# A change to a kernel

A Trainium2 kernel in Tile. Each change is traced through the code before it is run; then its result is given, and at the end why.

## The inputs

From the reference program:

~~~python
D_MODEL = 1024
BATCH = 1
SEQ = 256
DEPTH = 2
CTX_LEN = 256
GRID_W = 64
FN_GROUPS = 4
FN_GROUP_DIM = 128
FN_WIDTH = FN_GROUPS * FN_GROUP_DIM
DA_HEADS = 4
DA_HEAD_DIM = 64
DA_V_DIM = 2 * DA_HEAD_DIM
DA_QK_WIDTH = DA_HEADS * 2 * DA_HEAD_DIM
DA_V_WIDTH = DA_HEADS * DA_V_DIM
DA_Q_BLOCK = 128
NA_HEADS = 8
NA_HEAD_DIM = 64
NA_WIDTH = NA_HEADS * NA_HEAD_DIM
NA_ROWS = 8
NA_COLS = 16
NA_Q_BLOCK_W = 16
NA_K_BLOCK_W = 32
ROPE_THETA = 10000.0
ROPE_AXIS_DIM = DA_HEAD_DIM // 2
N_BRANCH = 3
PROJ_SPLITS = (
    FN_WIDTH,
    FN_WIDTH + DA_QK_WIDTH,
    FN_WIDTH + 2 * DA_QK_WIDTH,
    FN_WIDTH + 2 * DA_QK_WIDTH + DA_V_WIDTH,
    FN_WIDTH + 2 * DA_QK_WIDTH + DA_V_WIDTH + NA_WIDTH,
    FN_WIDTH + 2 * DA_QK_WIDTH + DA_V_WIDTH + 2 * NA_WIDTH,
    FN_WIDTH + 2 * DA_QK_WIDTH + DA_V_WIDTH + 3 * NA_WIDTH,
)
PROJ_WIDTH = PROJ_SPLITS[-1] + N_BRANCH * D_MODEL
D_FF = 2816
CONV_W = 3
N_MOD = 6
NORM_EPS = 1e-6
SUBLN_EPS = 1e-5
NEG_INF = -1e30
def setup_inputs(seed=0):
    out = dict(first_inputs(seed))
    for name, value in second_inputs(seed + 1).items():
        if name != "x":
            out[name + "_2"] = value
    return out
def setup_inputs(seed=0):
    import zlib
    import numpy as np
    out = dict(_drawn_inputs(seed))
    spreads = {}
    factors = {'g_mix': 8.0,
     'g_ffn': 5.57,
     'b_gate': 8.0,
     'lam': 3.034,
     'subln_g': 8.0,
     'rpb': 8.0,
     'conv_b': 5.706,
     'ffn1_norm_2': 4.843,
     'mix_norm_2': 3.89,
     'ffn2_norm_2': 6.025,
     'kv_norm_2': 8.0,
     'nsa_k_norm_2': 8.0,
     'cmp_pos_k_2': 8.0,
     'cmp_pos_v_2': 24.592,
     'nsa_q_norm_2': 8.0}
    for name, (base, spread) in spreads.items():
        noise = np.random.default_rng([zlib.crc32(name.encode()), seed]).standard_normal(out[name].shape)
        drawn = base * np.exp(spread * noise) if base else spread * noise
        out[name] = __import__('jax').numpy.asarray(drawn.astype(out[name].dtype))
    for name, factor in factors.items():
        out[name] = (out[name] * factor).astype(out[name].dtype)
    return out
~~~

## The kernel

This version passes the check below. Parts that the changes do not touch are left out, as marked.

~~~python
import math
from contextlib import ExitStack, contextmanager
import numpy as np
import concourse.bass as bass
from concourse import mybir
F32 = mybir.dt.float32
R32 = mybir.dt.float32r
AF = mybir.ActivationFunctionType
ALU = mybir.AluOpType
AX = mybir.AxisListType
PSUM = bass.MemoryType.PSUM
D = 1024
NT = 256
DFF = 2816
NF = DFF // 128
KD = D // 128
NEG = -1e30
# ... lines 18 to 21 left out
def _consts():
    c = {}
    p = np.arange(128)
    ident = np.eye(128, dtype=np.float32)
    tri_sb = np.where(p[:, None] >= p[None, :], np.float32(NEG), np.float32(0))
    tri_at = np.where(p[None, :] > p[:, None], np.float32(NEG), np.float32(0))
# ... lines 28 to 36 stand in the diff
    b2 = np.concatenate([np.cos(b), -np.sin(b)], 1) / 16
    b2 = b2.reshape(2, 128, 512).transpose(1, 0, 2).reshape(128, 1024)
    c["k_dft"] = np.concatenate([cs, b2], 1).astype(np.float32)
    t = np.arange(NT)
    d = p % 64
    axis, half, f = d // 32, (d // 16) % 2, d % 16
    inv = np.float32(10000.0) ** (-np.arange(16, dtype=np.float32) / 16)
    pos = np.where(axis[:, None] == 0, (t // 64)[None, :], (t % 64)[None, :]).astype(np.float32)
    ang = pos * inv[f][:, None]
    sgn = np.where(half == 0, -1.0, 1.0).astype(np.float32)[:, None]
    inv2 = np.power(np.float32(500000.0), -np.arange(0, 16, 2, dtype=np.float32) / 16)
    rot = d < 16
    ang2 = t[None, :].astype(np.float32) * inv2[d % 8][:, None]
    sgn2 = np.where(d < 8, -1.0, 1.0).astype(np.float32)[:, None]
    cos2 = np.where(rot[:, None], np.cos(ang2), np.float32(1))
    sin2 = np.where(rot[:, None], np.sin(ang2) * sgn2, np.float32(0))
    c["k_rope"] = np.concatenate([np.cos(ang), np.sin(ang) * sgn], 1).astype(np.float32)
    c["k_rope2"] = np.concatenate([cos2, sin2], 1).astype(np.float32)
# ... lines 55 to 58 left out
    na = np.where(ok, np.float32(0), np.float32(NEG))
    ce = np.arange(16) * 16 + 31
    tt = p[:, None, None] + 128 * np.arange(2)[None, :, None]
    cm = np.where(((ce[None, None, :] <= tt) & (np.arange(16) < 15)[None, None, :]) | (tt < 31),
                  np.float32(0), np.float32(NEG)).reshape(128, 32)
    av = (tt[:, :, 0] >= 31).astype(np.float32)
    blkpos = (np.arange(128) % 15) * 16 + 31
    ang3 = blkpos[:, None].astype(np.float32) * inv2[None, :]
    c["k_small"] = np.concatenate([na, cm, av, np.cos(ang3), np.sin(ang3)], 1).astype(np.float32)
    return {n: np.ascontiguousarray(v, dtype=np.float32) for n, v in c.items()}
# ... lines 69 to 81 left out
def _pack_vec(I):
    vec = np.zeros((128, NV), np.float32)
    vec2 = np.zeros((128, NV2), np.float32)
    def put(n, a):
        o, w = VOFF[n]
        (vec2 if n in dict(_VEC2) else vec)[:, o:o + w] = a
    for n in ("b_ada", "g_mix", "g_ffn", "b_gate", "conv_w", "conv_b", "g_final", "ffn1_norm_2",
              "mix_norm_2", "ffn2_norm_2", "kv_norm_2", "subln_g", "c", "c_ctx"):
        put(n, I[n].reshape(-1, 128).T)
    put("qn", np.tile(I["nsa_q_norm_2"].reshape(64), 2)[:, None])
    put("kn", np.tile(I["nsa_k_norm_2"][1:], (1, 2)).T)
    put("pos_k", I["cmp_pos_k_2"].reshape(16, 128).T)
    put("pos_v", I["cmp_pos_v_2"].reshape(16, 128).T)
# ... lines 95 to 98 left out
    put("w2v", np.concatenate([w2v, w2v], 2).reshape(128, 256))
    return vec, vec2
def _pack_stream(I, order):
    out = np.zeros((NCH, CH, 128, 128), np.float32)
# ... lines 103 to 117 left out
def _arrays(I, order):
    A = dict(_consts())
    A["vec"], A["vec2"] = _pack_vec(I)
    x = np.stack([I["x"].reshape(NT, D), I["ctx"].reshape(NT, D)])
    A["xt"] = np.ascontiguousarray(x.reshape(2, NT, KD, 128).transpose(0, 3, 2, 1))
    A["wada"] = np.ascontiguousarray(
        I["w_ada"].reshape(2, KD, 128, 3, 2, 1024).transpose(0, 3, 1, 4, 2, 5)).reshape(96, 128, 1024)
    w1 = np.stack([I["cmp_k_w1_2"], I["cmp_v_w1_2"]]).reshape(2, 4, 4, 128, 256)
    A["cw1"] = np.ascontiguousarray(w1.transpose(0, 1, 3, 2, 4)).reshape(8, 128, 1024)
    r = I["rpb"][:, :, ::-1, ::-1].reshape(2, 8 * 465)
# ... lines 128 to 134 stand in the diff
class _Stop(Exception):
    pass
class Builder:
    def __init__(self, nc, tc, A, out, dbg=None):
        self.nc, self.tc, self.A, self.out, self.dbg = nc, tc, A, out, dbg
        self.order = []
# ... lines 141 to 148 left out
    def pool(self, name, bufs=1, space=None):
        stop = None
        kw = {} if space is None else dict(space=space)
        with self.tc.tile_pool(name=name, bufs=bufs, **kw) as p:
# ... lines 153 to 161 left out
    def ps(self, tag):
        return self.psp.tile([128, 512], F32, tag=tag, name="ps_" + tag, bufs=self.psb[tag])
    def wt(self):
# ... lines 165 to 167 left out
        if i % CH == 0:
            self.raw = self.rawp.tile([128, CH, 128], F32, tag="raw", name="raw")
            nc.sync.dma_start(self.raw, self.A["wst"][i // CH].rearrange("p (c n) -> p c n", n=128))
# ... lines 171 to 177 left out
    def mm3(self, out, sh, sl, mh, ml, start, stop):
        mm = self.nc.tensor.matmul
        mm(out, sh, mh, start=start, stop=False)
        mm(out, sh, ml, start=False, stop=False)
        mm(out, sl, mh, start=False, stop=stop)
    def fm(self, spec, xh, xl, cols, tag="mm"):
# ... lines 184 to 186 left out
        ps = self.ps(tag)
        n = cols.stop - cols.start
        for k in range(kn):
            h, l, s = self.wt()
            self.mm3(ps[:, :n], h[:, s], l[:, s], xh[:, k, cols], xl[:, k, cols], k == 0, k == kn - 1)
        return ps
    def tm(self, spec, xh, xl, ntb, tags=("mm", "mm", "s", "s")):
# ... lines 194 to 196 left out
        mm = self.nc.tensor.matmul
        for k in range(kn):
# ... lines 199 to 201 left out
            for t in range(ntb):
                ah, al = xh[:, k, t * 128:(t + 1) * 128], xl[:, k, t * 128:(t + 1) * 128]
                mm(pss[t], ah, wh, start=k == 0, stop=False)
                mm(pss[t], ah, wl, start=False, stop=False)
                mm(pss[t], al, wh, start=False, stop=k == kn - 1)
        return pss
    def split(self, src, h, l, eng=None):
        self.nc.scalar.copy(h, src)
        (eng or self.nc.vector).tensor_sub(l, src, h.bitcast(F32))
# ... lines 211 to 213 left out
    def rstd(self, acc, dim, eps, tag="t"):
        nc = self.nc
        n = acc.shape[-1] // 128
        ps = self.ps(tag)
# ... lines 218 to 221 left out
        nc.vector.tensor_scalar(m, ps[:, :n], 1.0 / dim, eps, op0=ALU.mult, op1=ALU.add)
        r = self.smp.tile([128, n], F32, tag="rs_r", name="rs_r", bufs=4)
        self.pow_half(r, m)
        return r
    def bcast(self, r, n, tag="t"):
        ps = self.ps(tag)
        for t in range(n):
            self.nc.tensor.matmul(ps[:, t * 128:(t + 1) * 128], r[:, t:t + 1].to_broadcast([128, 128]),
                                  self.ident, start=True, stop=True)
        return ps
    def acc_sq(self, acc, i, src, scale=1.0):
        nc = self.nc
        if i == 0:
            nc.scalar.activation(acc, src, AF.Square, scale=scale)
            return
        sq = self.smp.tile([128, NT], F32, tag="sq", name="sq", bufs=2)
        nc.scalar.activation(sq, src, AF.Square, scale=scale)
        eng = nc.gpsimd if i < 6 else nc.vector
        eng.tensor_add(acc, acc, sq)
    def newacc(self, tag):
        return self.smp.tile([128, NT], F32, tag="acc" + tag, name="acc", bufs=1)
# ... lines 243 to 256 left out
    def load_consts(self):
        nc, A = self.nc, self.A
# ... lines 259 to 262 left out
        self.ident, self.ones = [ksq[:, i * 128:(i + 1) * 128] for i in range(2)]
# ... lines 264 to 274 left out
    def gemv(self, l, g):
        nc = self.nc
        ps = self.ps("g")
        for k in range(KD):
            for hf in range(2):
                raw = self.rawp.tile([128, CH, 128], F32, tag="raw", name="raw")
                r2 = raw.rearrange("p c n -> p (c n)")
# ... lines 282 to 305 left out
        elif g == 1:
            gt = self.cst.tile([128, KD, 2], F32, name=f"gt{l}")
# ... lines 308 to 320 left out
            t = self.smp.tile([128, NT], F32, tag="sq", name="nm_t", bufs=2)
# ... lines 322 to 326 left out
    def first_block(self):
        nc, A = self.nc, self.A
# ... lines 329 to 391 left out
    def fourier(self, l, co, fah, fal):
        nc = self.nc
        ns = 2 if co else 1
        W = ns * NT
        with self.pool("fo") as fp:
            cf = fp.tile([128, 1280], F32, name="dft")
# ... lines 398 to 427 left out
        for t, ps in enumerate(pss):
            self.split(ps, vh[:, t], vl[:, t])
    def branch(self, l, b, wname, xh, xl, js, macc, co, mh=None, ml=None):
        nc = self.nc
        W = 512 if co else NT
        for j in js:
            pg = self.fm(("w_in", l, 0, KD, slice(3584 + b * 1024 + j * 128, 3584 + b * 1024 + (j + 1) * 128)),
                         self.ah, self.al, slice(0, W))
            T = self.smp.tile([128, W], F32, tag="br_t", name="br_t")
# ... lines 437 to 446 left out
    def mixer(self, l, co, accx, accc):
        nc = self.nc
        ns = 2 if co else 1
        W = ns * NT
# ... lines 451 to 487 left out
    def residual(self, ps, g, j, ns, accx, accc, post=None):
# ... lines 489 to 495 left out
    def att_tile(self, shape, dt, tag, bufs=1):
        return self.atp.tile(shape, dt, tag=tag, name=tag, bufs=bufs)
    def rope_mul(self, src, tab, mask, out, scale=None):
# ... lines 499 to 509 left out
    def da_head(self, l, co, h, vh, vl, dbh, dbl):
        nc = self.nc
        ns = 2 if co else 1
        W = ns * NT
        mask = [i ^ 16 for i in range(32)]
        qk = []
        for name, c0, w, sc in (("q", 512, W, 0.125), ("k", 1024, 512, None)):
            ps = self.fm(("w_in", l, 0, KD, slice(c0 + h * 128, c0 + (h + 1) * 128)), self.ah, self.al, slice(0, w))
            th = self.att_tile([128, 512], R32, name + "h", 2)
# ... lines 519 to 530 left out
        qh, ql, kh, kl = qk
        po = self.ps("o")
        for s in range(ns):
# ... lines 534 to 538 left out
            for t in range(2):
                qc = slice(s * NT + t * 128, s * NT + (t + 1) * 128)
                sm = self.att_tile([128, 8], F32, "da_sm", 2)
                P = []
                for m in range(2):
# ... lines 544 to 548 left out
                    nc.scalar.activation(p[:, :n], ps[:, :n], AF.Exp, bias=sm[:, m:m + 1],
                                         accum_out=sm[:, 2 + m:3 + m])
# ... lines 551 to 556 left out
                pt = self.ps("t")
# ... lines 558 to 567 left out
        sq = self.att_tile([128, 512], F32, "P", 3)
# ... lines 569 to 574 left out
    def na_pair(self, l, co, p, vh, vl, nch, ncl):
        nc = self.nc
        ns = 2 if co else 1
        W = ns * NT
        ps = self.fm(("w_in", l, 0, KD, slice(2048 + p * 128, 2048 + (p + 1) * 128)), self.ah, self.al, slice(0, W))
        qh = self.att_tile([128, 512], R32, "qh", 2)
        ql = self.att_tile([128, 512], R32, "ql", 2)
# ... lines 582 to 584 left out
        ps = self.fm(("w_in", l, 0, KD, slice(2560 + p * 128, 2560 + (p + 1) * 128)), self.ah, self.al, slice(0, 512))
        kh = self.att_tile([128, 512], R32, "kh", 2)
        kl = self.att_tile([128, 512], R32, "kl", 2)
        self.split(ps, kh, kl)
        for hh in range(2):
            h = 2 * p + hh
            rr = slice(64 * hh, 64 * hh + 64)
            bm = []
            rp = self.A["rpbf"]
            for qt in range(2):
# ... lines 595 to 602 left out
                nc.gpsimd.tensor_tensor(bm[qt].rearrange("p (a b) -> p a b", a=4),
                                        br[:, ::-1].rearrange("p (a b) -> p a b", a=4),
                                        self.small[:, None, 0:64].to_broadcast([128, 4, 64]), op=ALU.add)
            po = self.ps("o")
            for s in range(ns):
# ... lines 608 to 612 left out
                for t in range(2):
                    qc = slice(s * NT + t * 128, s * NT + (t + 1) * 128)
                    sm = self.att_tile([128, 8], F32, "da_sm", 2)
                    ps = self.ps("s")
                    self.mm3(ps[:, :n], qh[rr, qc], ql[rr, qc], kh[rr, k0:k0 + n], kl[rr, k0:k0 + n], True, True)
                    if s == 0:
                        nc.vector.tensor_add(ps[:, :NT], ps[:, :NT], bm[t])
                    nc.vector.tensor_reduce(sm[:, 0:1], ps[:, :n], axis=AX.X, op=ALU.max, negate=True)
                    P = self.att_tile([128, 512], F32, "P", 3)
                    nc.scalar.activation(P[:, :n], ps[:, :n], AF.Exp, bias=sm[:, 0:1], accum_out=sm[:, 1:2])
                    nc.vector.reciprocal(sm[:, 2:3], sm[:, 1:2])
                    nc.vector.tensor_scalar(P[:, :n], P[:, :n], sm[:, 2:3], None, op0=ALU.mult)
                    pt = self.ps("t")
                    for k in range(nk):
                        nc.tensor.transpose(pt[:, k * 128:(k + 1) * 128], P[:, k * 128:(k + 1) * 128], self.ident)
                    v = pt[:, :n].rearrange("p (k q) -> p k q", q=128)
                    self.split(v, wh[:, :nk, t * 128:(t + 1) * 128], wl[:, :nk, t * 128:(t + 1) * 128])
                for k in range(nk):
                    kt = k + k0 // 128
                    e = slice(p * 128, (p + 1) * 128)
                    self.mm3(po[:, s * NT:(s + 1) * NT], vh[:, kt, e], vl[:, kt, e], wh[:, k], wl[:, k],
                             k == 0, k == nk - 1)
            self.split(po[rr, :W], nch[rr, p, :W], ncl[rr, p, :W])
    def conv_ffn(self, l, co, accx, accc, post=None):
        nc = self.nc
        ns = 2 if co else 1
        W = ns * NT
        nh = NF // ns
        with self.pool("ff") as fp:
            for c in range(ns):
                gh = fp.tile([128, nh, W], R32, tag="gh", name="gh")
                gl = fp.tile([128, nh, W], R32, tag="gl", name="gl")
                for i in range(nh):
                    ab = []
                    for half in range(2):
                        f = half * NF + c * nh + i
                        ps = self.fm(("w_up", l, 0, KD, slice(f * 128, (f + 1) * 128)), self.ah, self.al, slice(0, W))
                        u = fp.tile([128, ns, NT], F32, tag="u" + "ab"[half], name="u", bufs=2)
                        pv = ps[:, :W].rearrange("p (s n) -> p s n", s=ns)
                        w = [self.vec("conv_w", (l * 3 + j) * 44 + f) for j in range(3)]
                        nc.scalar.activation(u, pv, AF.Identity, scale=w[1], bias=self.vec("conv_b", l * 44 + f))
                        nc.vector.scalar_tensor_tensor(u[:, :, 1:], pv[:, :, :-1], w[0], u[:, :, 1:],
                                                       op0=ALU.mult, op1=ALU.add)
                        nc.vector.scalar_tensor_tensor(u[:, :, :-1], pv[:, :, 1:], w[2], u[:, :, :-1],
                                                       op0=ALU.mult, op1=ALU.add)
# ... lines 658 to 660 left out
                    self.split(ab[0], gh[:, i], gl[:, i])
# ... lines 662 to 669 left out
    def prep(self, acc, targets):
        nc = self.nc
        def post(j):
            if acc is not None:
                self.acc_sq(acc, j, self.hx[:, j])
            for gcol, (oh, ol) in targets:
                g = gcol(j)
                nc.scalar.activation(oh[:, j], self.hx[:, j], AF.Identity, scale=g)
# ... lines 678 to 691 left out
        self.nc.scalar.copy(R, self.bcast(r, 2)[:, :NT])
        return R
    def gaincol(self, n, i=0):
        return lambda j: self.vec(n, i * 8 + j)
    def second_block(self, acc1, acc2):
        nc, A = self.nc, self.A
# ... lines 698 to 707 stand in the diff
                nc.tensor.matmul(ps[:, t:t + 1], acc2[:, t * 128:(t + 1) * 128], self.ones[:, 0:1],
                                 start=True, stop=True)
            m = self.smp.tile([128, 2], F32, tag="rs_m", name="rs_m")
            r12 = self.smp.tile([128, 2], F32, tag="rs_r", name="r12", bufs=4)
            nc.vector.tensor_mul(m, r1, r1)
            nc.vector.tensor_mul(m, m, ps[:, 0:2])
            nc.vector.tensor_scalar(m, m, 1.0 / D, 1e-6, op0=ALU.mult, op1=ALU.add)
# ... lines 715 to 738 left out
            self.rope2 = c2.tile([128, 2, NT], F32, name="rope2")
            nc.scalar.dma_start(self.rope2, A["k_rope2"].rearrange("p (c n) -> p c n", c=2))
# ... lines 741 to 751 left out
    def store(self, j):
        nc = self.nc
        ps = self.ps("t")
        for t in range(2):
            nc.tensor.transpose(ps[:, t * 128:(t + 1) * 128], self.hx[:, j, t * 128:(t + 1) * 128], self.ident)
        o = self.smp.tile([128, NT], F32, tag="sq", name="st", bufs=2)
# ... lines 758 to 760 left out
    def swiglu(self, name, l, O, R, post):
        nc = self.nc
        a = slice(0, NT)
        with self.pool("f2") as fp:
            gh = fp.tile([128, NF, NT], R32, name="g2h")
            gl = fp.tile([128, NF, NT], R32, name="g2l")
            for i in range(NF):
                u = []
                for half in range(2):
                    f = half * NF + i
                    ps = self.fm((name + "_w_in_2", l, 0, KD, slice(f * 128, (f + 1) * 128)), *O, a)
                    t = fp.tile([128, NT], F32, tag="u" + "ab"[half], name="u", bufs=2)
# ... lines 773 to 776 left out
                self.split(u[0], gh[:, i], gl[:, i])
            for j in range(KD):
                ps = self.fm((name + "_w_out_2", l, 0, NF, slice(j * 128, (j + 1) * 128)), gh, gl, a)
                nc.vector.scalar_tensor_tensor(self.hx[:, j], ps[:, a], 0.5, self.hx[:, j],
                                               op0=ALU.mult, op1=ALU.add)
# ... lines 782 to 787 left out
    def sb_mixer(self, O, r, R, post):
        nc = self.nc
        with self.pool("sb") as sp:
            T = lambda w, tag, dt=F32, bufs=2: sp.tile([128, w], dt, tag=tag, name=tag, bufs=bufs)
            vh = sp.tile([128, 2, D], R32, name="vh")
            vl = sp.tile([128, 2, D], R32, name="vl")
            oh = sp.tile([128, KD, NT], R32, name="oh")
            ol = sp.tile([128, KD, NT], R32, name="ol")
            for hf in range(2):
                c = slice(hf * 512, (hf + 1) * 512)
                pss = self.tm(("sb_w_qkv_2", 0, 0, KD, slice(2048 + hf * 512, 2048 + (hf + 1) * 512)), *O, 2)
                for t, ps in enumerate(pss):
                    ins = nc.scalar.activation(vh[:, t, c], ps, AF.Identity, scale=r[:, t:t + 1])
                    nc.vector.scalar_tensor_tensor(vl[:, t, c], ps, r[:, t:t + 1], vh[:, t, c].bitcast(F32),
# ... lines 802 to 808 stand in the diff
                                 *O, slice(0, NT))
                    f = T(NT, "f")
                    if i == 0:
                        nc.vector.scalar_tensor_tensor(f, ps[:, :NT], sc, R, op0=ALU.mult, op1=ALU.mult)
                    else:
                        nc.vector.tensor_mul(f, ps[:, :NT], R)
# ... lines 815 to 821 stand in the diff
                    z = self.ps("s")
                    self.mm3(z[:, 0:256], kh[rr, 0:128], kl[rr, 0:128], qh[rr], ql[rr], True, True)
                    self.mm3(z[:, 256:384], kh[rr, 128:256], kl[rr, 128:256], qh[rr, 128:256], ql[rr, 128:256],
                             True, True)
                    zm, a = T(384, "zm"), T(384, "a")
                    nc.vector.tensor_add(zm, z[:, :384], self.mask_sb)
                    nc.vector.scalar_tensor_tensor(a, zm, -1.0, zm, op0=ALU.mult, op1=ALU.max)
                    nc.scalar.activation(a, a, AF.Exp, scale=-1.0)
                    nc.scalar.activation(a, a, AF.Ln, bias=1.0)
                    nc.vector.scalar_tensor_tensor(a, zm, 0.0, a, op0=ALU.max, op1=ALU.add)
                    E = self.ps("tg"[hh])
                    nc.tensor.matmul(E[:, 0:256], self.suff, a[:, 0:256], start=True, stop=False)
                    nc.tensor.matmul(E[:, 128:256], self.ones, a[:, 256:384], start=False, stop=True)
                    nc.tensor.matmul(E[:, 256:384], self.suff, a[:, 256:384], start=True, stop=True)
                    nc.vector.tensor_sub(zm, zm, E[:, :384])
                    nc.scalar.activation(zm, zm, AF.Exp)
                    wh, wl = T(384, "wth", R32), T(384, "wtl", R32)
                    self.split(zm, wh, wl, nc.gpsimd)
                    e = slice(p * 128, (p + 1) * 128)
                    o = hh * 256
                    self.mm3(po[:, o:o + 256], vh[:, 0, e], vl[:, 0, e], wh[:, 0:256], wl[:, 0:256], True, False)
                    self.mm3(po[:, o + 128:o + 256], vh[:, 1, e], vl[:, 1, e], wh[:, 256:384], wl[:, 256:384],
                             False, True)
                for hh in range(2):
                    rr = slice(64 * hh, 64 * hh + 64)
                    self.split(po[rr, hh * 256:(hh + 1) * 256], oh[rr, p], ol[rr, p])
            self.out_proj("sb_w_out_2", oh, ol, post)
    def rope_part(self, src, out, T):
        nc = self.nc
        mask = [i ^ 8 if i < 16 else i for i in range(32)]
        sh, t1 = T(NT, "rp_s"), T(NT, "rp_1")
        nc.vector.stream_shuffle(sh, src, mask)
# ... lines 854 to 861 stand in the diff
        return ps
    def nsa_kv(self, O, r, R):
        nc = self.nc
        kp = self.kvp
        a = slice(0, NT)
        KKh = kp.tile([128, 4, 2, NT], R32, name="KKh")
        KKl = kp.tile([128, 4, 2, NT], R32, name="KKl")
# ... lines 869 to 876 stand in the diff
            T = lambda w, tag, dt=F32, bufs=2: tp.tile([128, w], dt, tag=tag, name=tag, bufs=bufs)
            v2 = T(448, "v2", bufs=1)
            nc.scalar.dma_start(v2, self.A["vec2"][:, 512:960])
            kn0, w2k, w2v = v2[:, 0:64], v2[:, 64:192], v2[:, 192:448]
            X2 = []
            for w in range(2):
                x2 = tp.tile([128, 5, NT], F32, name=f"x2{w}")
# ... lines 884 to 886 left out
                for q in range(2):
                    ps = unit(w * 256 + q * 128)
                    f = T(NT, "f")
# ... lines 890 to 892 left out
                        nc.scalar.copy(x2[0:64, 2 * q + hf], s)
                        nc.vector.tensor_copy(x2[64:128, 2 * q + hf, 0:255], s[:, 1:256])
            for b, i in ((0, 2), (1, 4)):
                for q in range(2):
                    ps = unit(i * 256 + q * 128)
# ... lines 898 to 904 stand in the diff
                    rb = T(256, "rb")
                    nc.vector.tensor_copy(rb.rearrange("p (a d) -> p a d", d=64),
                                          r4[:, :, None].to_broadcast([128, 4, 64]))
                    pr = self.ps("t")
                    for t in range(2):
                        c = slice(t * 128, (t + 1) * 128)
                        nc.tensor.matmul(pr[:, c], rb[:, c], self.ident, start=True, stop=True)
                    nc.vector.scalar_tensor_tensor(f, f, self.vec("kn", b), pr[:, a], op0=ALU.mult, op1=ALU.mult)
                    kr = T(NT, "sq")
                    self.rope_part(f, kr, T)
                    for hf in range(2):
                        s, o = slice(64 * hf, 64 * hf + 64), slice(64 - 64 * hf, 128 - 64 * hf)
                        g = 2 * q + hf
                        self.split(kr[s], KKh[s, g, b], KKl[s, g, b])
                        nc.scalar.copy(KKh[o, g, b], kr[s])
                        nc.vector.tensor_copy(KKl[o, g, b], KKl[s, g, b].bitcast(F32))
            cols = list(range(768, 1024)) + list(range(1280, 1536))
            for t, ps in enumerate(self.tm(("nsa_w_kv_2", 0, 0, KD, cols), *O, 2)):
                pv = ps.rearrange("p (g d) -> p g d", d=64)
                for c in (slice(0, 64), slice(64, 128)):
                    nc.scalar.activation(V2h[:, t, :, c], pv, AF.Identity, scale=r[:, t:t + 1])
                    nc.vector.scalar_tensor_tensor(V2l[:, t, :, c], pv, r[:, t:t + 1],
                                                   V2h[:, t, :, c].bitcast(F32), op0=ALU.mult, op1=ALU.subtract)
            nc.vector.memset(KC, 0.0)
            for w in range(2):
                hps = [self.ps("s") for _ in range(2)]
                for q in range(4):
                    raw = self.rawp.tile([128, CH, 128], F32, tag="raw", name="raw")
                    rw = raw.rearrange("p (l a) n -> p l (a n)", l=4)
                    nc.sync.dma_start(rw, self.A["cw1"][w * 4 + q].rearrange("p (l n) -> p l n", l=4))
                    for l in range(4):
                        lp = 4 * q + l
                        mv = X2[w][:, :, 2 * lp:2 * lp + 225:16]
# ... lines 938 to 962 stand in the diff
                    nc.tensor.matmul(po[0:N, 0:64], hid[:, ht, 0:N], w2k[:, ht * 64:(ht + 1) * 64],
                                     start=ht == 0, stop=ht == 1)
                kc, kn, kr, t1 = T(64, "kc"), T(64, "kn_"), T(128, "kr"), T(32, "t1")
                s1 = T(4, "s1")
                nc.vector.tensor_copy(kc[0:N], po[0:N, 0:64])
                nc.scalar.activation(kn[0:N], kc[0:N], AF.Square, accum_out=s1[0:N, 0:1])
                nc.vector.tensor_scalar(s1[0:N, 1:2], s1[0:N, 0:1], 1.0 / 64, 1e-6, op0=ALU.mult, op1=ALU.add)
# ... lines 970 to 972 left out
                cs, sn = self.small[0:N, 98:106], self.small[0:N, 106:114]
                x1, x2 = kn[0:N, 0:8], kn[0:N, 8:16]
                tt = [t1[0:N, 8 * i:8 * i + 8] for i in range(4)]
                nc.vector.tensor_mul(tt[0], x1, cs)
                nc.vector.tensor_mul(tt[1], x2, sn)
                nc.vector.tensor_mul(tt[2], x2, cs)
# ... lines 979 to 983 left out
                pt = self.ps("t")
                nc.tensor.transpose(pt[:, 0:N], kr[0:N], self.ident[0:N, 0:N])
                nc.vector.tensor_copy(KC[:, :, 0:15], pt[:, 0:N].rearrange("p (g c) -> p g c", g=4))
    def nsa_mixer(self, O, r, post):
        nc = self.nc
        a = slice(0, NT)
        KKh, KKl, V2h, V2l, KC, VCh, VCl = self.kvs
        cmask = self.small[:, 64:96].rearrange("p (t c) -> p t c", t=2)
        with self.pool("ns") as sp:
            T = lambda w, tag, dt=F32, bufs=2, p=128: sp.tile([p, w], dt, tag=tag, name=tag, bufs=bufs)
            oh = sp.tile([128, KD, NT], R32, name="oh")
            ol = sp.tile([128, KD, NT], R32, name="ol")
            rh = T(6, "rh", bufs=1)
# ... lines 997 to 1000 left out
            gf = T(NT, "gf", bufs=1)
            nc.vector.tensor_copy(gf[0:48], ps[0:48, a])
            pt = self.ps("t")
            gt = sp.tile([128, 2, 3, 16], F32, name="gt")
            for t in range(2):
                nc.tensor.transpose(pt[:, t * 48:(t + 1) * 48], gf[0:48, t * 128:(t + 1) * 128],
                                    self.ident[0:48, 0:48])
                nc.scalar.activation(gt[:, t].rearrange("p b h -> p (b h)"), pt[:, t * 48:(t + 1) * 48], AF.Tanh,
                                     scale=rh[:, t:t + 1])
# ... lines 1010 to 1022 stand in the diff
                                            op0=ALU.mult, op1=ALU.add)
                self.pow_half(rq[:, 0:4], m)
                for t in range(2):
# ... lines 1026 to 1083 stand in the diff
                    v = lambda V, t: V[:, t, b * 4 + g]
                    self.mm3(po2, v(V2h, 0), v(V2l, 0), PTh[:, b, :, 0:256], PTl[:, b, :, 0:256], b == 0, False)
# ... lines 1086 to 1092 stand in the diff
            self.out_proj("nsa_w_out_2", oh, ol, post)
def make(nc, dbg=None):
    A = {n: nc.dram_tensor(n, s, F32, kind="ExternalInput").ap() for n, s in SHAPES.items()}
    out = nc.dram_tensor("out_0_dram", (1, NT, D), F32, kind="ExternalOutput").ap()
    d = None
    if dbg:
        d = (dbg[0], nc.dram_tensor("dbg", dbg[1], F32, kind="ExternalOutput").ap())
    import concourse.tile as _tile
    with _tile.TileContext(nc) as tc:
        b = Builder(nc, tc, A, out, d)
# ... lines 1103 to 1109 left out
    I = {n: np.ascontiguousarray(v) for n, v in inputs.items()}
    r = _run(nc, [_arrays(I, b.order)], core_ids=[0])
    return r.results[0]["out_0_dram"]
~~~

## The check

Each version is built for the chip and then run in the instruction-level simulator with its race detector on. The run must end, and the outputs must be finite and agree with the reference within bounds. A version can fail by a data race, a semaphore race, a deadlock, NaN or inf, wrong values, a read of memory that it has not written, or a refusal by the build. The simulator fills memory that was never written with NaN and refuses most reads of bytes that still belong to an earlier tile. Tile gives a tile its slot at its first write; tiles of one tag take their slots in the order in which the code first writes them, while other ready work may be reordered; a deadlock over slots is found when the kernel is built.

## Change 1, to the kernel above

~~~diff
--- before.py
+++ after.py
@@ -28,9 +28,10 @@
     suff = (p[:, None] >= p[None, :]).astype(np.float32)
     ones = np.ones((128, 128), np.float32)
     blk = (p[:, None] // 64 == np.arange(2)[None, :]).astype(np.float32)
+    vmask = (p[:, None] // 16 == p[None, :] // 64).astype(np.float32)
     mask_sb = np.concatenate([tri_sb, np.zeros((128, 128), np.float32), tri_sb], 1)
     c["k_sq"] = np.concatenate([ident, ones], 1)
-    c["k_sq2"] = np.concatenate([suff, tri_at, mask_sb, blk], 1)
+    c["k_sq2"] = np.concatenate([suff, tri_at, mask_sb, blk, vmask], 1)
     a = 2 * np.pi * np.outer(np.arange(128), np.arange(128)) / 128
     cs = np.concatenate([np.cos(a), np.sin(a)], 1) / math.sqrt(128)
     b = 2 * np.pi * (np.outer(np.arange(256), np.arange(256)) % 256) / 256
@@ -128,7 +129,7 @@
     A["rpbf"] = np.ascontiguousarray(np.pad(r, ((0, 0), (64, 64))))
     A["wst"] = _pack_stream(I, order)
     return A
-SHAPES = dict(k_sq=(128, 256), k_sq2=(128, 642), k_dft=(128, 1280), k_rope=(128, 512), k_rope2=(128, 512),
+SHAPES = dict(k_sq=(128, 256), k_sq2=(128, 770), k_dft=(128, 1280), k_rope=(128, 512), k_rope2=(128, 512),
               k_small=(128, 114), vec=(128, NV), vec2=(128, NV2),
               xt=(2, 128, KD, NT), wada=(96, 128, 1024), cw1=(8, 128, 1024), rpbf=(2, 8 * 465 + 128),
               wst=(NCH, 128, CH * 128))
@@ -698,10 +699,14 @@
         with ExitStack() as st:
             e = st.enter_context
             c2 = e(self.pool("c2"))
-            ksq2 = c2.tile([128, 642], F32, name="ksq2")
+            ksq2 = c2.tile([128, 770], F32, name="ksq2")
             nc.scalar.dma_start(ksq2, A["k_sq2"])
             self.suff, self.tri = ksq2[:, 0:128], ksq2[:, 128:256]
-            self.mask_sb, self.blk = ksq2[:, 256:640], ksq2[:, 640:642]
+            self.mask_sb, self.blk, self.vmask = ksq2[:, 256:640], ksq2[:, 640:642], ksq2[:, 642:770]
+            self.identr = c2.tile([128, 128], R32, name="identr")
+            self.trir = c2.tile([128, 128], R32, name="trir")
+            nc.vector.tensor_copy(self.identr, self.ident)
+            nc.vector.tensor_copy(self.trir, ksq2[:, 128:256])
             r1 = self.rstd(acc1, D, 1e-6)
             ps = self.ps("t")
             for t in range(2):
@@ -802,7 +807,7 @@
                                                    op0=ALU.mult, op1=ALU.subtract)
             with self.tc.issue_after(ins.ins):
                 nc.scalar.preload_act_table_set("natural_log_exp_and_others")
-            for p in range(8):
+            def unit(p):
                 qk = []
                 for i, sc in ((0, 0.125), (1, 1.0)):
                     ps = self.fm(("sb_w_qkv_2", 0, 0, KD, slice(i * D + p * 128, i * D + (p + 1) * 128)),
@@ -815,7 +820,12 @@
                     h, l = T(NT, f"h{i}", R32), T(NT, f"l{i}", R32)
                     self.split(f, h, l, nc.gpsimd)
                     qk += [h, l]
-                qh, ql, kh, kl = qk
+                return qk
+            nxt = unit(0)
+            for p in range(8):
+                qh, ql, kh, kl = nxt
+                if p < 7:
+                    nxt = unit(p + 1)
                 po = self.ps("o")
                 for hh in range(2):
                     rr = slice(64 * hh, 64 * hh + 64)
@@ -854,8 +864,7 @@
         nc.gpsimd.tensor_mul(t1, src, self.rope2[:, 0])
         nc.vector.tensor_mul(sh, sh, self.rope2[:, 1])
         nc.vector.tensor_add(out, t1, sh)
-    def head_sums(self, sq):
-        ps = self.ps("g")
+    def head_sums(self, sq, ps):
         for t in range(2):
             self.nc.tensor.matmul(ps[:, 2 * t:2 * t + 2], sq[:, t * 128:(t + 1) * 128], self.blk,
                                   start=True, stop=True)
@@ -869,8 +878,8 @@
         V2h = kp.tile([128, 2, 8, 128], R32, name="V2h")
         V2l = kp.tile([128, 2, 8, 128], R32, name="V2l")
         KC = kp.tile([128, 4, 16], F32, name="KC")
-        VCh = kp.tile([16, 512], R32, name="VCh")
-        VCl = kp.tile([16, 512], R32, name="VCl")
+        VCh = kp.tile([32, 512], R32, name="VCh")
+        VCl = kp.tile([32, 512], R32, name="VCl")
         self.kvs = KKh, KKl, V2h, V2l, KC, VCh, VCl
         unit = lambda c0: self.fm(("nsa_w_kv_2", 0, 0, KD, slice(c0, c0 + 128)), *O, a)
         with self.pool("kvt") as tp:
@@ -898,7 +907,7 @@
                     f, sq = T(NT, "f"), T(NT, "sq")
                     nc.vector.tensor_mul(f, ps[:, a], R)
                     nc.scalar.activation(sq, f, AF.Square)
-                    pm = self.head_sums(sq)
+                    pm = self.head_sums(sq, ps[:, 256:512])
                     m, r4 = T(4, "m"), T(4, "r4")
                     nc.vector.tensor_scalar(m, pm[:, 0:4], 1.0 / 64, 1e-6, op0=ALU.mult, op1=ALU.add)
                     self.pow_half(r4, m)
@@ -938,25 +947,32 @@
                         for ht in range(2):
                             nc.tensor.matmul(hps[ht][:, 0:75].rearrange("p (g c) -> p g c", g=5),
                                              rw[:, l, ht * 128:(ht + 1) * 128], mv, start=lp == 0, stop=lp == 15)
-                hid = tp.tile([128, 2, 64], F32, tag="hid", name="hid")
+                hid = tp.tile([128, 2, 128], F32, tag="hid", name="hid")
                 nc.vector.memset(hid, 0.0)
-                hv = hid.rearrange("p t (g c) -> p t g c", c=16)[:, :, :, 0:15] if w else \
-                    hid[:, :, 0:60].rearrange("p t (g c) -> p t g c", c=15)
+                if w:
+                    h5 = hid.rearrange("p t (g u c) -> p t g u c", u=2, c=16)
+                    hvs = [h5[:, :, :, u, 0:15] for u in range(2)]
+                else:
+                    hvs = [hid[:, :, 0:60].rearrange("p t (g c) -> p t g c", c=15)]
                 for ht in range(2):
                     bc, xb, th = T(1, "bc"), T(60, "xb"), T(60, "th")
                     nc.vector.tensor_copy(bc, hps[ht][:, 60:61])
                     nc.vector.tensor_scalar(xb, hps[ht][:, 0:60], bc, 0.5, op0=ALU.add, op1=ALU.mult)
                     nc.scalar.activation(th, xb, AF.Tanh)
                     v3 = lambda x: x.rearrange("p (g c) -> p g c", g=4)
-                    nc.vector.scalar_tensor_tensor(hv[:, ht], v3(th), 1.0, v3(xb),
-                                                   op0=ALU.add, op1=ALU.mult)
+                    for hv in hvs:
+                        nc.vector.scalar_tensor_tensor(hv[:, ht], v3(th), 1.0, v3(xb), op0=ALU.add, op1=ALU.mult)
                 po = self.ps("o")
                 if w == 1:
                     for g in range(4):
                         for ht in range(2):
-                            nc.tensor.matmul(po[0:16, g * 128:(g + 1) * 128], hid[:, ht, 16 * g:16 * g + 16],
+                            nc.tensor.matmul(po[0:32, g * 128:(g + 1) * 128], hid[:, ht, 32 * g:32 * g + 32],
                                              w2v[:, ht * 128:(ht + 1) * 128], start=ht == 0, stop=ht == 1)
-                    self.split(po[0:16], VCh, VCl)
+                    vc = T(512, "vc", bufs=1)
+                    nc.vector.tensor_tensor(vc[0:32].rearrange("p (g n) -> p g n", g=4),
+                                            po[0:32].rearrange("p (g n) -> p g n", g=4),
+                                            self.vmask[0:32, None, :].to_broadcast([32, 4, 128]), op=ALU.mult)
+                    self.split(vc[0:32], VCh, VCl)
                     continue
                 N = 60
                 for ht in range(2):
@@ -1010,13 +1026,13 @@
             nc.vector.tensor_scalar(gt, gt, 1.0, 0.5, op0=ALU.add, op1=ALU.mult)
             for t in range(2):
                 nc.vector.tensor_scalar(gt[:, t, 2], gt[:, t, 2], self.small[:, 96 + t:97 + t], None, op0=ALU.mult)
-            for p in range(8):
-                g = p // 2
+            def unit(p):
                 ps = self.fm(("nsa_w_in_2", 0, 0, KD, slice(p * 128, (p + 1) * 128)), *O, a)
                 sq, qg, qf = T(NT, "sq"), T(NT, "qg"), T(NT, "qf")
                 nc.scalar.activation(sq, ps[:, a], AF.Square)
                 nc.scalar.activation(qg, ps[:, a], AF.Identity, scale=self.vec("qn"))
-                pm = self.head_sums(sq)
+                pm = ps[:, 256:260]
+                self.head_sums(sq, ps[:, 256:512])
                 m, rq = T(4, "m"), T(8, "rq")
                 for t in range(2):
                     nc.vector.tensor_scalar(m[:, 2 * t:2 * t + 2], pm[:, 2 * t:2 * t + 2], rh[:, 2 + t:3 + t], 1e-6,
@@ -1026,58 +1042,77 @@
                     c = slice(2 * t, 2 * t + 2)
                     nc.vector.tensor_scalar(rq[:, c], rq[:, c], r[:, t:t + 1], 0.125, op0=ALU.mult, op1=ALU.mult)
                 nc.vector.tensor_scalar(rq[:, 4:8], rq[:, 0:4], -1.0, None, op0=ALU.mult)
-                nrq = rq[:, 4:8].rearrange("p (t h) -> p t h", t=2)
                 self.rope_part(qg, qf, T)
                 qh, ql = T(NT, "qh", R32), T(NT, "ql", R32)
                 self.split(qf, qh, ql, nc.gpsimd)
+                return qf, qh, ql, rq
+            nxt = unit(0)
+            for p in range(8):
+                g = p // 2
+                qf, qh, ql, rq = nxt
+                if p < 7:
+                    nxt = unit(p + 1)
+                nrq = rq[:, 4:8].rearrange("p (t h) -> p t h", t=2)
+                prq = rq[:, 0:4].rearrange("p (t h) -> p t h", t=2)
                 PTh = sp.tile([128, 2, 2, 384], R32, tag="PTh", name="PTh", bufs=2)
                 PTl = sp.tile([128, 2, 2, 384], R32, tag="PTl", name="PTl", bufs=2)
-                CTh = sp.tile([16, 2, NT], R32, tag="CTh", name="CTh", bufs=1)
-                CTl = sp.tile([16, 2, NT], R32, tag="CTl", name="CTl", bufs=1)
+                CTh, CTl = T(NT, "CTh", R32, 1, 32), T(NT, "CTl", R32, 1, 32)
+                mx = sp.tile([128, 2, 4, 2, 2], F32, tag="mx", name="mx", bufs=2)
+                nm, sm, cf = mx[:, :, 1], mx[:, :, 2], mx[:, :, 3]
+                cs = sp.tile([128, 2, 2, 16], F32, tag="cs", name="cs", bufs=2)
+                cm = sp.tile([128, 2, 2, 2], F32, tag="cm", name="cm", bufs=2)
+                bc = lambda x: x[:, :, :, None].to_broadcast([128, 2, 2, 16])
                 for hh in range(2):
                     h = 2 * p + hh
                     rr = slice(64 * hh, 64 * hh + 64)
                     A, B = (self.ps("s"), self.ps("s")) if hh == 0 else (self.ps("mm"), self.ps("mm"))
                     A2 = A[:, 0:256].rearrange("p (b n) -> p b n", b=2)
+                    B2 = B.rearrange("p (b n) -> p b n", b=2)
+                    tri = self.trir[:, None, :].to_broadcast([128, 2, 128])
+                    self.mm3(A2, qh[rr, 0:128], ql[rr, 0:128], KKh[rr, g, :, 0:128], KKl[rr, g, :, 0:128],
+                             True, False)
+                    nc.tensor.matmul(A2, self.identr, tri, start=False, stop=True)
                     Ac = A[:, 256:288].rearrange("p (t c) -> p t c", t=2)
-                    B2 = B.rearrange("p (b n) -> p b n", b=2)
-                    self.mm3(A2, qh[rr, 0:128], ql[rr, 0:128], KKh[rr, g, :, 0:128], KKl[rr, g, :, 0:128],
-                             True, True)
                     for t in range(2):
                         nc.tensor.matmul(Ac[:, t], qf[rr, t * 128:(t + 1) * 128], KC[rr, g], start=True, stop=True)
-                    self.mm3(B2, qh[rr, 128:256], ql[rr, 128:256], KKh[rr, g], KKl[rr, g], True, True)
-                    tb = self.tri[:, None, :].to_broadcast([128, 2, 128])
-                    nc.vector.tensor_add(A2, A2, tb)
-                    nc.vector.tensor_add(Ac, Ac, cmask)
-                    nc.vector.tensor_add(B2[:, :, 128:256], B2[:, :, 128:256], tb)
-                    mx = sp.tile([128, 4, 2, 3], F32, tag="mx", name="mx", bufs=2)
-                    mm, nm, sm, cf = [mx[:, i] for i in range(4)]
-                    nc.vector.tensor_reduce(mm[:, 0, 0:2], A2, axis=AX.X, op=ALU.max)
-                    nc.vector.tensor_reduce(mm[:, :, 2], Ac, axis=AX.X, op=ALU.max)
-                    nc.vector.tensor_reduce(mm[:, 1, 0:2], B2, axis=AX.X, op=ALU.max)
-                    nc.vector.tensor_mul(nm, mm, nrq[:, :, hh][:, :, None].to_broadcast([128, 2, 3]))
-                    PA, PB = T(288, "PA"), T(512, "PB")
-                    srcs = [(PA[:, 0:128], A[:, 0:128], 0, 0), (PA[:, 128:256], A[:, 128:256], 0, 1),
-                            (PA[:, 256:272], A[:, 256:272], 0, 2), (PA[:, 272:288], A[:, 272:288], 1, 2),
-                            (PB[:, 0:256], B[:, 0:256], 1, 0), (PB[:, 256:512], B[:, 256:512], 1, 1)]
-                    for d, s, t, b in srcs:
-                        nc.scalar.activation(d, s, AF.Exp, scale=rq[:, 2 * t + hh:2 * t + hh + 1],
-                                             bias=nm[:, t, b:b + 1], accum_out=sm[:, t, b:b + 1])
-                    nc.vector.reciprocal(cf, sm)
-                    nc.vector.tensor_mul(cf, cf, gt[:, :, :, h])
-                    for d, c, n in ((PA[:, 0:256], cf[:, 0, 0:2], 128), (PA[:, 256:288], cf[:, :, 2], 16),
-                                    (PB, cf[:, 1, 0:2], 256)):
+                    nc.vector.tensor_add(cs[:, :, hh], Ac, cmask)
+                    self.mm3(B2, qh[rr, 128:256], ql[rr, 128:256], KKh[rr, g], KKl[rr, g], True, False)
+                    nc.tensor.matmul(B2[:, :, 128:256], self.identr, tri, start=False, stop=True)
+                    mm = mx[:, hh, 0]
+                    nc.vector.tensor_reduce(mm[:, 0], A2, axis=AX.X, op=ALU.max)
+                    nc.vector.tensor_reduce(mm[:, 1], B2, axis=AX.X, op=ALU.max)
+                    nc.vector.tensor_mul(nm[:, hh], mm, nrq[:, :, hh][:, :, None].to_broadcast([128, 2, 2]))
+                    PA, PB = T(256, "PA"), T(512, "PB")
+                    for t, d, s, n in ((0, PA, A, 128), (1, PB, B, 256)):
+                        for b in range(2):
+                            nc.scalar.activation(d[:, b * n:(b + 1) * n], s[:, b * n:(b + 1) * n], AF.Exp,
+                                                 scale=prq[:, t, hh:hh + 1], bias=nm[:, hh, t, b:b + 1],
+                                                 accum_out=sm[:, hh, t, b:b + 1])
+                    nc.vector.reciprocal(cf[:, hh], sm[:, hh])
+                    nc.vector.tensor_mul(cf[:, hh], cf[:, hh], gt[:, :, 0:2, h])
+                    for d, c, n in ((PA, cf[:, hh, 0, 0:2], 128), (PB, cf[:, hh, 1, 0:2], 256)):
                         d = d.rearrange("p (b n) -> p b n", b=2)
                         nc.gpsimd.tensor_tensor(d, d, c[:, :, None].to_broadcast([128, 2, n]), op=ALU.mult)
+                    if hh == 1:
+                        nc.vector.tensor_reduce(cm[:, 0], cs, axis=AX.X, op=ALU.max)
+                        nc.gpsimd.tensor_sub(cs, cs, bc(cm[:, 0]))
+                        nc.gpsimd.tensor_mul(cs, cs, bc(prq))
+                        nc.scalar.activation(cs, cs, AF.Exp)
+                        nc.vector.tensor_reduce(cm[:, 1], cs, axis=AX.X, op=ALU.add)
+                        nc.vector.reciprocal(cm[:, 0], cm[:, 1])
+                        nc.vector.tensor_mul(cm[:, 0], cm[:, 0], gt[:, :, 2, 2 * p:2 * p + 2])
+                        nc.gpsimd.tensor_mul(cs, cs, bc(cm[:, 0]))
                     for b, tag in ((0, "t"), (1, "g")):
                         pt = self.ps(tag)
                         for i, s in enumerate((PA[:, b * 128:(b + 1) * 128], PB[:, b * 256:b * 256 + 128],
                                                PB[:, b * 256 + 128:b * 256 + 256])):
                             nc.tensor.transpose(pt[:, i * 128:(i + 1) * 128], s, self.ident)
-                        nc.tensor.transpose(pt[0:16, 384:512], PA[:, 256 + 16 * b:272 + 16 * b], self.ident)
+                        if hh == 1:
+                            nc.tensor.transpose(pt[0:32, 384:512], cs[:, b].rearrange("p h c -> p (h c)"), self.ident)
                         self.split(pt[:, 0:384], PTh[:, b, hh], PTl[:, b, hh])
-                        c = slice(b * 128, (b + 1) * 128)
-                        self.split(pt[0:16, 384:512], CTh[:, hh, c], CTl[:, hh, c])
+                        if hh == 1:
+                            c = slice(b * 128, (b + 1) * 128)
+                            self.split(pt[0:32, 384:512], CTh[:, c], CTl[:, c])
                 po = self.ps("o")
                 po2 = po.rearrange("p (h n) -> p h n", h=2)
                 for b in range(2):
@@ -1086,7 +1121,8 @@
                     self.mm3(po2[:, :, 128:256], v(V2h, 1), v(V2l, 1), PTh[:, b, :, 256:384], PTl[:, b, :, 256:384],
                              False, False)
                 gc = slice(g * 128, (g + 1) * 128)
-                self.mm3(po2, VCh[:, gc], VCl[:, gc], CTh, CTl, False, True)
+                tw = lambda x: x[:, None, :].to_broadcast([32, 2, NT])
+                self.mm3(po2, VCh[:, gc], VCl[:, gc], tw(CTh), tw(CTl), False, True)
                 for hh in range(2):
                     rr = slice(64 * hh, 64 * hh + 64)
                     self.split(po[rr, hh * 256:(hh + 1) * 256], oh[rr, p], ol[rr, p])
~~~

### Trace

1. The hunks, in order.
- `_consts`, `SHAPES`, `ksq2`: a new 128-column `vmask`; `k_sq2` grows from 642 to 770 columns.
- `second_block`: new R32 tiles `identr` and `trir`, copied on VectorE.
- `sb_mixer`: the q/k projection becomes `unit(p)`, issued one trip ahead. Tags `h0,l0,h1,l1,f` and PSUM tag "mm".
- `head_sums`: writes columns 256.. of the caller's PSUM tile instead of a "g" tile.
- `nsa_kv`: `VCh/VCl` get 32 partitions, `hid` gets 128 columns with duplicated blocks, and `vc` is `po` times `vmask`.
- `nsa_mixer`: `unit(p)` runs one trip ahead. The triangle mask is added by a matmul. The compressed softmax moves to `cs`/`cm` for both heads. `CTh/CTl` become [32, 256], and the last `mm3` broadcasts them.

2. Constants: 128+128+384+2+128 = 770, which matches `SHAPES` and the slice `642:770`. `vmask[p, j]` is 1 where p//16 == j//64, so rows 0-15 keep columns 0-63 and rows 16-31 keep columns 64-127.

3. Weight stream. Does the earlier `unit(p + 1)` reorder `self.wt()`? The calls still run p = 0..7 with no other `fm` in the loop, and `_arrays(I, b.order)` packs from the recorded order in any case.

4. Slots under the prefetch. In `sb_mixer`, `h0..l1` have `bufs=2`. `unit(0)` takes slot 0, trip 0 issues `unit(1)` into slot 1, and trip 1 issues `unit(2)`, which needs slot 0. All readers of slot 0 are in `unit(0)` or in trip 0, earlier in program order. Trip 7 issues nothing. In `nsa_mixer` the same count holds for `qf, qh, ql, rq`. The "mm" tile of `unit(p+1)` is fully read inside `unit` (`sq`, `qg`, `m`) before `A, B = self.ps("mm"), self.ps("mm")` at hh == 1. Two live "mm" tiles were already required by that line. No slot cycle appears.

5. `head_sums` in the projection's bank. Its `start=True` matmuls write columns 256:258 and 258:260. The Trainium skill, PSUM — Partial Sum Buffer, states that a first matmul clears the written-bits of the whole bank on the quadrants it touches, and leaves the data. The `fm` group is complete by then, since `sq` is computed from it, and nothing accumulates there afterwards. Columns 0:256 stay readable for `qg`. In `nsa_kv`, `pm[:, 0:4]` of the returned slice is columns 256:260, the written ones. Accesses to one PSUM tile by two engines are serialised by Tile.

6. Triangle by matmul, bank A. `mm3(A2, ..., True, False)` opens the group and sets the bits on columns 0:256. `matmul(A2, self.identr, tri, start=False, stop=True)` follows at once and adds `ident.T @ tri`. Only then come the two `Ac` matmuls with `start=True` at columns 256:272 and 272:288. The Trainium skill, TensorE: Matmul & The Clock Gate, states that matmuls start and end in program order. The two accesses share one tile, so the add lands while the bits are set. In bank B the add covers columns 128:256 and 384:512, both set by the preceding `mm3` with nothing between. The moving size is 2×128 = 256, within 512. Both operands are R32, written by `tensor_copy` in `second_block`, in the same pool `c2` as `ksq2`. Rounding of -1e30 to R32 leaves a huge negative value, and 0 × -1e30 is zero, so the sum equals the old VectorE add.

7. Is a zero-step moving operand legal? `tri` and `tw(CTh)` broadcast on the middle dimension, with a unit-step inner run of 128 or 256 elements. Partitions come from dimension 0 only. The printed code broadcasts a stationary operand in `bcast`, which is a different role and F32. On a zero step in an R32 moving operand the Trainium skill does not say, so this stays an open build risk.

8. `mx` is [128, hh, 4, t, b]. `mm = mx[:, hh, 0]` has rows t=0 from `A2` and t=1 from `B2`, each reducing to [128, 2]. `nm[:, hh]` is written whole, `sm[:, hh, t, b]` is written by four activations, and `cf[:, hh]` is written before its reads. `prq[:, t, hh]` is `rq[:, 2t+hh]`, as before. `gt[:, :, 0:2, h]` is [128, t, b], matching `cf[:, hh]`. Each half of `mx` is written in its own hh trip before use.

9. `cs` is [128, t, hh, 16]. `cs[:, :, hh]` is written from `Ac + cmask` on VectorE with one PSUM input, at hh = 0 and 1, before the hh == 1 block reads all of it. The result is exp((s − max)·prq), equal to the old scale-and-bias form. `cm[:, 0]`, `prq` and `gt[:, :, 2, 2p:2p+2]` are all ordered [t, hh]. A masked entry gives -1e30 × prq, finite, and exp gives 0. Rows with token < 31 have mask 0 everywhere and are zeroed by the factor already folded into `gt[:, t, 2]`. The maximum entry gives 1, so the sum is at least 1 and the reciprocal is finite. The three GpSimd instructions touch only SBUF.

10. Transposes. The loop variable `b` selects t in `cs[:, b]`, as the old offset `256 + 16*b` did. `(h c)` merges contiguous dimensions to 32 columns, so `pt[0:32, 384:512]` has row 16·hh + c. `CTh[:, c]` is written for columns 0:128 and 128:256 at hh == 1, covering all 256 before the last `mm3`. At hh == 0 columns 384:512 are neither written nor read. With `bufs=1`, trip p+1's write of `CTh` follows trip p's reading matmul, which is earlier in program order.

11. Compressed values. `h5` splits 128 as g=4, u=2, c=16, so the column is 32g+16u+c, and c = 15 stays at the memset zero. `hid[:, ht, 32g:32g+32]` yields rows 0-15 and 16-31 with the same values. Each g group finishes both ht matmuls before the next `start`, and all 512 columns of `po[0:32]` are written. The host line `np.concatenate([w2v, w2v], 2)` duplicates the 64 output columns, so after `vmask` rows 0-15 feed output partitions 0-63 and rows 16-31 feed 64-127. In the final `mm3`, partition j < 64 receives head 0's weights and j ≥ 64 head 1's, in both 256-column halves. The split reads `po[0:64, 0:256]` for hh = 0 and `po[64:128, 256:512]` for hh = 1, which is the right pairing. The contraction is 32 on both operands from partition 0. The w = 0 path uses only `hid[:, ht, 0:60]`, unchanged in content.

12. Space per partition. `c2` grows by 512+512+512 = 1536 bytes. `kvt` grows by 2048 (`vc`) + 512 (`hid`). In `ns`, `CTh/CTl` shrink by 2048 bytes while `cs`, `cm` and `mx` add under 500. The lines that would give a total are left out, so no sum can be formed. PSUM tags are unchanged.

13. Weighing. No fault follows from the printed lines. The riskiest new access is the `start=False` triangle matmul onto `A2`, in a bank where `Ac` later clears the bits. It is closed by `nc.tensor.matmul(A2, self.identr, tri, start=False, stop=True)` standing before the `Ac` loop. The remaining doubts are a build refusal of the broadcast R32 moving operands or of the added SBUF, both only possible. The forecast is a pass.

Verdict before the run: it passes the check (chance of passing: 72 in 100).

### Result

The version passed the check.

## Why change 1 passed

A near version failed with a data race:

~~~text
PsumBankConflict: PSUM bank conflict (core 0): PE WRITE(ps_s_22795) and the earlier PE WRITE(ps_s_22795) both use PSUM bank 5, partitions 0-31, and nothing orders them: the earlier instruction is PE instruction #14121 and engine PE is only synchronized with PE instructions through #14113. PSUM collision: two Tensor Engine matmuls from different row tiles (stationary operands at SBUF partitions 0 and 64, tiling mode 64x128) write the same PSUM bank quadrant (partitions 0-127 and 0-127) without ordering. The PE array runs different row tiles of one tiling mode concurrently; on trn2 this is NRT error 1004 (PSUM_COLLISION) at 4 or more fp32 columns per matmul and silently wrong sums at 1-2 colum [cut]
~~~

From that version to this one (the hunks that bear on the fault; 2 others are left out):

~~~diff
--- before.py
+++ after.py
@@ -1070,26 +1073,14 @@
                              True, False)
                     nc.tensor.matmul(A2, self.identr, tri, start=False, stop=True)
-                    if hh == 0:
-                        Ac = A[:, 256:320].rearrange("p (t h c) -> p t h c", t=2, h=2)
-                        for t in range(2):
-                            for h2 in range(2):
-                                r2 = slice(64 * h2, 64 * h2 + 64)
-                                nc.tensor.matmul(Ac[:, t, h2], qf[r2, t * 128:(t + 1) * 128], KC[r2, g],
-                                                 start=True, stop=True)
-                        cs, cm = sp.tile([128, 2, 2, 16], F32, tag="cs", name="cs", bufs=2), T(4, "cm")
-                        bc = lambda x: x[:, :, :, None].to_broadcast([128, 2, 2, 16])
-                        cm2 = cm.rearrange("p (t h) -> p t h", t=2)
-                        nc.vector.tensor_add(cs, Ac, cmask[:, :, None, :].to_broadcast([128, 2, 2, 16]))
-                        nc.vector.tensor_reduce(cm2, cs, axis=AX.X, op=ALU.max)
-                        nc.gpsimd.tensor_sub(cs, cs, bc(cm2))
-                        nc.gpsimd.tensor_mul(cs, cs, bc(prq))
-                        nc.scalar.activation(cs, cs, AF.Exp)
-                        nc.vector.tensor_reduce(sm[:, :, :, 2].rearrange("p h t -> p t h"), cs, axis=AX.X, op=ALU.add)
+                    Ac = A[:, 256:288].rearrange("p (t c) -> p t c", t=2)
+                    for t in range(2):
+                        nc.tensor.matmul(Ac[:, t], qf[rr, t * 128:(t + 1) * 128], KC[rr, g], start=True, stop=True)
+                    nc.vector.tensor_add(cs[:, :, hh], Ac, cmask)
                     self.mm3(B2, qh[rr, 128:256], ql[rr, 128:256], KKh[rr, g], KKl[rr, g], True, False)
                     nc.tensor.matmul(B2[:, :, 128:256], self.identr, tri, start=False, stop=True)
-                    mm = mx[:, hh, 0, :, 0:2]
+                    mm = mx[:, hh, 0]
                     nc.vector.tensor_reduce(mm[:, 0], A2, axis=AX.X, op=ALU.max)
                     nc.vector.tensor_reduce(mm[:, 1], B2, axis=AX.X, op=ALU.max)
-                    nc.vector.tensor_mul(nm[:, hh, :, 0:2], mm, nrq[:, :, hh][:, :, None].to_broadcast([128, 2, 2]))
+                    nc.vector.tensor_mul(nm[:, hh], mm, nrq[:, :, hh][:, :, None].to_broadcast([128, 2, 2]))
                     PA, PB = T(256, "PA"), T(512, "PB")
                     for t, d, s, n in ((0, PA, A, 128), (1, PB, B, 256)):
~~~

The weakest place was the compressed-score matmuls into bank `A`. The rule comes from the message and from the Trainium skill, PSUM — Partial Sum Buffer: two matmuls from different row tiles of one tiling mode must not write one bank and quadrant unordered. Program order on TensorE does not keep them apart.

The near version, under `if hh == 0:`, looped `h2` over `qf[r2, ...]` and `KC[r2, g]`, so stationary operands at partitions 0 and 64 both wrote the one `self.ps("s")` tile. That matches `ps_s_22795` and "partitions 0 and 64, tiling mode 64x128". The pair is likely an `h2 = 1` matmul against an earlier partition-0 one. Each `Ac` matmul writes 16 fp32 columns, within the message's range for error 1004 (not run on a chip).

This version keeps `nc.tensor.matmul(Ac[:, t], qf[rr, ...], KC[rr, g], ...)`, as the original kernel did. The line `A, B = (self.ps("s"), self.ps("s")) if hh == 0 else (self.ps("mm"), self.ps("mm"))` gives each `rr` its own tiles, so each tile sees one 64-row tile only. The heads meet in SBUF, through `tensor_add(cs[:, :, hh], Ac, cmask)`. The `self.identr` matmul contracts over 128 rows, outside the 64x128 mode; the simulator accepted it, and on the chip it is not run.

The trace in hindsight. The forecast was right, but the trace never tested the row-tile hazard. Step 6 carried the verdict on written-bits and on matmuls starting and ending in program order, which is true but allows overlap between row tiles. Step 13 therefore named a different risk and closing line.

Step 12 is false in "`cs`, `cm` and `mx` add under 500": with `bufs=2` they add 512 + 64 + (256 − 192) = 640 bytes.

Steps 3, 4 and 11 rested on left-out lines: how `order` is recorded, the PSUM slot counts, and the shape of `w2v`. The pass settles the doubts of steps 7 and 12, broadcast R32 moving operands and SBUF space, for the build and simulator only.

To carry over. When a change adds or merges matmuls into one PSUM tile, list each one's stationary start partition and contraction size; two of one tiling mode with stationary operands at partitions 0 and 64 must not write one bank and quadrant unordered, and separate PSUM tiles keep them apart, since TensorE program order does not.
